# A change to a kernel

A Trainium2 kernel in raw Bass. Each change is traced through the code before it is run; then its result is given, and at the end why.

## The inputs

From the reference program:

~~~python
D_MODEL = 1024
BATCH = 1
SEQ = 256
DEPTH = 2
N_A = DEPTH // 2
N_B = DEPTH - N_A
N_META = 16
POOL_WINDOWS = (2, 4, 8, 16)
N_POOL_GROUPS = len(POOL_WINDOWS)
POOL_GROUP_DIM = D_MODEL // N_POOL_GROUPS
MAX_WINDOW = max(POOL_WINDOWS)
N_HEADS = 8
QK_NOPE_DIM = 128
QK_ROPE_DIM = 64
V_HEAD_DIM = 128
Q_LORA_RANK = 384
KV_LORA_RANK = 256
ROPE_THETA = 10000.0
ATTN_SCALE = (QK_NOPE_DIM + QK_ROPE_DIM) ** -0.5
Q_BLOCK = 128
N_EXPERT_GROUPS = 4
EXPERTS_PER_GROUP = 8
N_EXPERTS = N_EXPERT_GROUPS * EXPERTS_PER_GROUP
TOP_K_IN_GROUP = 2
D_EXPERT = 256
MOE_GROUP_ROWS = 256
RMS_EPS = 1e-6
NEG_INF = -1e30
D_FF = 2816
NORM_EPS = 1e-6
NSA_HEADS = 8
NSA_KV_HEADS = 2
NSA_GROUP = NSA_HEADS // NSA_KV_HEADS
NSA_HEAD_DIM = 64
CMP_BLOCK = 32
CMP_STRIDE = 16
SEL_BLOCK = 64
SEL_TOPK = 16
WINDOW = 512
FORCE_SCORE = 1e4
SSD_HEADS = 16
SSD_HEAD_DIM = 64
SSD_D_INNER = SSD_HEADS * SSD_HEAD_DIM
SSD_GROUPS = 2
SSD_STATE = 128
SSD_CONV = 4
SSD_CHUNK = 128
SSD_NORM_EPS = 1e-5
def setup_inputs(seed=0):
    out = dict(first_inputs(seed))
    for name, value in second_inputs(seed + 1).items():
        if name != "x":
            out[name + "_2"] = value
    return out
def setup_inputs(seed=0):
    import zlib
    import numpy as np
    out = dict(_drawn_inputs(seed))
    spreads = {}
    factors = {'b_q_norm': 3.362,
     'router_g_bias': 3.202,
     'a_cmp_pe_k_2': 191.128,
     'a_cmp_pe_v_2': 8.0,
     'c_w1_2': 8.0,
     'c_w2_2': 8.0,
     'c_ln_b_2': 5.739,
     'c_k_k_2': 7.438}
    for name, (base, spread) in spreads.items():
        noise = np.random.default_rng([zlib.crc32(name.encode()), seed]).standard_normal(out[name].shape)
        drawn = base * np.exp(spread * noise) if base else spread * noise
        out[name] = __import__('jax').numpy.asarray(drawn.astype(out[name].dtype))
    for name, factor in factors.items():
        out[name] = (out[name] * factor).astype(out[name].dtype)
    return out
~~~

## The kernel

This version passes the check below. Parts that the changes do not touch are left out, as marked.

~~~python
import math
from contextlib import ExitStack
import numpy as np
import concourse.bass as bass
from concourse import mybir
F32 = mybir.dt.float32
F32R = mybir.dt.float32r
ALU = mybir.AluOpType
ACT = mybir.ActivationFunctionType
AX = mybir.AxisListType.X
P = 128
D = 1024
KT = D // P
SEQ = 256
N_META = 16
L1 = SEQ + N_META
Q_TILES_1 = [(0, 128), (128, 128), (256, 16)]
# ... lines 18 to 30 left out
N_EXP = N_GROUPS * PER_GROUP
TURNS = N_EXP // 4
D_EXP = 256
CAP = 32
# ... lines 35 to 62 left out
C_IOTA = C_RWK + 2 * RC
C_HSEL = C_IOTA + 8
C_TWO = C_HSEL + 2
C_QUART = C_TWO + N_GROUPS + N_EXP
C_SLOT = C_QUART + 1
C_SINH = C_SLOT + CAP
C_TAIL = C_SINH + L1
C_END = C_TAIL + N_META
# ... lines 71 to 109 left out
SLOTS = 8
UNIT = 2048
# ... lines 112 to 169 left out
EXTRA = 6
# ... lines 171 to 247 left out
        self.sem = nc.alloc_semaphore(name)
# ... lines 249 to 252 left out
    def at(self, n):
        return self.sem, self.base + n
    def one(self):
        self.given += 1
        return self.sem, 1
# ... lines 258 to 262 left out
class Stream:
# ... lines 264 to 267 left out
        self.units, at = [], {}
# ... lines 269 to 281 left out
    def assign(self):
        self.slot, self.before, self.turn = [], [], []
        used, turns = [s - SLOTS for s in range(SLOTS)], [0] * (SLOTS + EXTRA)
# ... lines 285 to 321 left out
class Core:
    def __init__(self, nc, ins):
# ... lines 324 to 329 left out
        self.cst = nc.alloc_sbuf_tensor("cst", [P, C_END], F32)
        self.vec = nc.alloc_sbuf_tensor("vec", [P, VEC_ROWS], F32)
        self.stream = Stream(nc, ins)
        self.ps = nc.alloc_psum_tensor("ps", [P, 8, 512], F32)
        self.small = nc.alloc_sbuf_tensor("small", [P, 8], F32)
# ... lines 335 to 346 left out
    def fullest(self, engine, count):
        return engine.value_load(count[0:1, 0:1], min_val=0, max_val=L1)
    def con(self, at, n=P):
        return self.cst[:, at:at + n]
    def col(self, name, i=0, n=1):
        at = VEC_AT[name] + i
# ... lines 353 to 356 left out
def rms_norm(K, src, dst, gain, eps=1e-6, add_to=None, factor=1.0):
# ... lines 358 to 362 left out
    with nc.Block() as block:
# ... lines 364 to 383 left out
        def _(dve):
# ... lines 385 to 389 left out
            last = nc.vector.tensor_tensor(dst, dst, K.rs[:, 1:2, 0:T].to_broadcast([P, n, T]), ALU.mult)
# ... lines 391 to 396 left out
        self.name, self.x, self.store, self.T, self.token_tiles, self.by, self.after, self.onto = name, x, store, T, tiles, by, after, onto
# ... lines 398 to 404 left out
class Linears:
    def __init__(self, K, group):
        self.K, self.group = K, group
        self.loads = [(g, b) for g in group for b in range(len(g.loads))]
    def run(self, before={}, banks=8):
        K, nc, S = self.K, self.K.nc, self.K.stream
# ... lines 411 to 414 left out
        for i, (g, b) in enumerate(self.loads):
# ... lines 416 to 424 left out
        with nc.Block() as block:
# ... lines 426 to 429 left out
            def _(pe):
                before.get("tensor", lambda pe: None)(pe)
                seen = set()
                for n, (i, (at, cw, tile)) in enumerate(tiles):
# ... lines 434 to 444 left out
                    for k in range(g.nk):
                        wk = S.buf(units[i])[:, k * wide + at:k * wide + at + cw]
                        if g.token_tiles:
                            t0, tn = g.token_tiles[tile]
                            mm = nc.tensor.matmul(K.ps[0:tn, n % banks, 0:cw], g.x(k, t0, tn), wk, start=k == 0, stop=k == g.nk - 1)
# ... lines 450 to 452 left out
            def take(eng, by):
                for n, (i, (at, cw, tile)) in enumerate(tiles):
# ... lines 455 to 474 left out
def pool_mixer(K):
    nc, I, S = K.nc, K.ins, K.stream
    gt = KT // POOL_G
    band_unit, w_unit = S.take("pool_band"), S.take("pool_w")
    with ExitStack() as ctx:
        def sb(name, shape):
            return ctx.enter_context(nc.sbuf_tensor(name, shape, F32))
        rest, st = sb("pool_rest", [N_META, D]), sb("pool_st", [P, 3, 3])
        scaled_band = sb("pool_scaled_band", [P, POOL_G * (2 * REACH + N_META)])
        flat = lambda b: b[:].rearrange("p k t -> p (k t)")
        rows = flat(K.xn)[:, 0:2 * D].rearrange("p (i n) -> p i n", i=2)
        junk = flat(K.sq)[:, 0:2 * D].rearrange("p (i n) -> p i n", i=2)
        pooled = K.sq
        whole, edge = POOL_G * REACH, POOL_G * N_META
        parts = [(P, 0, whole), (P, whole, whole), (N_META, 2 * whole, edge)]
# ... lines 490 to 498 left out
        def _(sp):
            sp.dma_start(rows[:, 0], I["rows"][0:P * D].rearrange("(p n) -> p n", p=P)).then_inc(*head.dma())
            sp.dma_start(rest[:], I["rows_rest"].rearrange("(p n) -> p n", p=N_META)).then_inc(*tail.dma())
            sp.dma_start(rows[:, 1], I["rows"][P * D:].rearrange("(p n) -> p n", p=P)).then_inc(*tail.dma())
# ... lines 503 to 506 left out
            sp.dma_start(K.cst[:], I["constants"].rearrange("(p n) -> p n", p=P)).then_inc(*given.dma())
# ... lines 508 to 510 left out
        def _(pe):
            def mix(g):
                for m in range(gt):
                    f = g * gt + m
                    col = slice(f * P, (f + 1) * P)
# ... lines 516 to 520 left out
                    nc.tensor.matmul(out(SEQ, L1), rest[:, col], scaled_band[0:N_META, 2 * whole + g * N_META:2 * whole + (g + 1) * N_META],
# ... lines 522 to 540 left out
        def _(act):
# ... lines 542 to 545 left out
            for part, (n, x) in enumerate(((N_META, rest[:]), (P, rows[:, 1]))):
                link(act, K.act_step, nc.scalar.activation(junk[0:n, 1], x, ACT.Square, accum_out=st[0:n, 0, 2 - part:3 - part]))
            act.wait_ge(*squared_v.at(1))
            nc.scalar.activation(st[:, 1], st[:, 0], ACT.Sqrt, bias=eps, scale=1.0 / D).then_inc(*rooted.one())
# ... lines 550 to 559 left out
        def _(dve):
            for i, e in enumerate(EPS):
# ... lines 562 to 594 left out
def first_of(dve, K, mask, score, top):
    nc, n = K.nc, mask.shape[2]
    iota = K.con(C_IOTA + 8 - n, n).rearrange("p (a n) -> p a n", a=1).to_broadcast([P, 3, n])
    link(dve, K.dve_step, nc.vector.tensor_tensor(score, mask, iota, ALU.mult))
    link(dve, K.dve_step, nc.vector.reduce_max(top, score, AX))
    link(dve, K.dve_step, nc.vector.tensor_tensor(mask, score, top.to_broadcast([P, 3, n]), ALU.is_equal))
def moe(K, layer, gain):
    nc, S = K.nc, K.stream
    with ExitStack() as ctx:
        def sb(name, shape, dt=F32):
# ... lines 605 to 611 stand in the diff
        x_taken, xl_made = K.sig("x_taken"), K.sig("xl_made")
        routing = route(K, layer, ctx, gain, small, gate, pos, count, (xh, xl, xr), counted, placed, priced, x_taken, xl_made)
        gu_done, dn_done = K.sig("experts_gu_done"), K.sig("experts_dn_done")
        gu, dn = {}, {}
        for what, j in MOE_ORDER:
# ... lines 617 to 623 left out
        in_slots = experts_in_slots(K, layer, ctx, gate, pos, (xh, xl, xr), placed, x_taken, xl_made, gu, dn, gu_done, dn_done)
        over_all = experts_over_all(K, layer, ctx, small, in_slots["room"], in_slots["first_taken"], gate, priced, gu, dn, gu_done, dn_done)
        block = ctx.enter_context(nc.Block())
        @block.sync
        def _(sp):
            S.advance(sp)
        @block.tensor
        def _(pe):
            routing["tensor"](pe)
            pe.wait_ge(*counted.at(1))
            fullest = K.fullest(pe, count)
            in_slots["tensor_first"](pe)
            with pe.If(fullest > CAP):
                over_all["tensor"](pe)
            with pe.Else():
                in_slots["tensor"](pe)
        @block.scalar
        def _(act):
            routing["scalar"](act)
            act.wait_ge(*counted.at(1))
            fullest = K.fullest(act, count)
            in_slots["scalar_first"](act)
            with act.If(fullest > CAP):
                over_all["scalar"](act)
            with act.Else():
                in_slots["scalar"](act)
        @block.vector
        def _(dve):
            routing["vector"](dve, in_slots["vector_first"])
            dve.wait_ge(*counted.at(1))
            fullest = K.fullest(dve, count)
            in_slots["vector_second"](dve)
            with dve.If(fullest > CAP):
                over_all["vector"](dve)
            with dve.Else():
                in_slots["vector"](dve)
        gu_done.given += KT * TURNS
        dn_done.given += 4 * TURNS
        S.extra = None
def route(K, layer, ctx, gain, small, gate, pos, count, x, counted, placed, priced, x_taken, xl_made):
    nc, S_ = K.nc, K.stream
    nr = N_GROUPS + N_EXP
    xh, xl, xr = x
    def sb(name, shape):
        return ctx.enter_context(nc.sbuf_tensor(f"{name}_{layer}", shape, F32))
# ... lines 669 to 681 left out
    def tensor(pe):
# ... lines 683 to 693 left out
        def turn(n):
            half, i = divmod(n, 3)
            t0, tn = Q_TILES_1[i]
            for k in range(4):
                mm = nc.tensor.transpose(K.ps[0:tn, n, k * P:(k + 1) * P], K.xn[:, 4 * half + k, t0:t0 + tn], K.con(C_ID))
# ... lines 699 to 701 left out
        for i, (t0, tn) in enumerate(Q_TILES_1):
            mm = nc.tensor.matmul(K.ps[0:tn, 7, AT + i:AT + i + 1], sums[:, t0:t0 + tn], K.con(C_QUART, 1), start=True, stop=True)
        mm.then_inc(*by_tokens.one())
        pe.wait_ge(*logits_out.at(1))
        for i, (t0, tn) in enumerate(Q_TILES_1):
            mm = nc.tensor.matmul(K.ps[0:tn, 6, AT + i * nr:AT + (i + 1) * nr], lgT[:, t0:t0 + tn], K.con(C_TWO, nr), start=True, stop=True)
# ... lines 708 to 711 left out
        for j, (t0, kn_) in enumerate(Q_TILES_1):
            mm = nc.tensor.matmul(K.ps[0:1, 7, 3 * N_EXP:4 * N_EXP], K.cst[0:kn_, C_ONE:C_ONE + 1], mask[0:kn_, j], start=j == 0, stop=j == 2)
        for i in range(3):
            for j in range(i + 1):
                kn_ = Q_TILES_1[j][1]
                before = K.cst[0:kn_, C_TRI:C_TRI + P] if j == i else K.cst[0:kn_, C_ONE:C_ONE + P]
                mm = nc.tensor.matmul(K.ps[:, 7, i * N_EXP:(i + 1) * N_EXP], before, mask[0:kn_, j], start=j == 0, stop=j == i)
        mm.then_inc(*found.one())
    def scalar(act):
# ... lines 721 to 727 stand in the diff
            nc.scalar.activation(K.sq[:, k], K.h[:, k], ACT.Square).then_inc(*squared.one())
        act.wait_ge(*summed.at(1))
        nc.scalar.copy(sums, K.ps[:, 7, 0:L1]).then_inc(*sums_out.one())
        act.wait_ge(*by_tokens.at(2))
        eps = EPS.index(1e-6)
        nc.scalar.activation(small[:, 0:2, 20:21].rearrange("p i a -> p (i a)"), K.ps[:, 7, AT:AT + 2], ACT.Sqrt, bias=K.eps[:, eps:eps + 1], scale=1.0 / D)
        nc.scalar.activation(small[0:N_META, 2, 20:21], K.ps[0:N_META, 7, AT + 2:AT + 3], ACT.Sqrt, bias=K.eps[0:N_META, eps:eps + 1],
                             scale=1.0 / D).then_inc(*rooted.one())
# ... lines 736 to 738 left out
        last.then_inc(*x_taken.one())
        act.wait_ge(*ex.at(1))
        nc.scalar.activation(small[:, :, 4:8], small[:, :, 0:4], ACT.Exp).then_inc(*exd.one())
        for n in range(3, 6):
            last = take(n)
        last.then_inc(*x_taken.one())
        act.wait_ge(*ex.at(2))
        nc.scalar.activation(small[:, :, 57:58], small[:, :, 56:57], ACT.Exp).then_inc(*exd.one())
    def vector(dve, build_first):
# ... lines 748 to 750 left out
        S = lambda a, b: small[:, :, a:b]
        groups = lambda ap: ap.rearrange("p t (g e) -> p t g e", g=N_GROUPS)
        of_group = S(12, 16).rearrange("p t (g e) -> p t g e", e=1).to_broadcast([P, 3, N_GROUPS, PER_GROUP])
        in_group = lambda a: S(a, a + PER_GROUP).rearrange("p t (g e) -> p t g e", g=1).to_broadcast([P, 3, N_GROUPS, PER_GROUP])
        for k in range(KT):
            v.tensor_scalar(K.xn[:, k], K.h[:, k], gain[:, k:k + 1], None, ALU.mult).then_inc(*scaled.one())
        do(v.memset(small[:], 1.0))
# ... lines 758 to 765 left out
        for i, (t0, tn) in enumerate(Q_TILES_1):
            last = v.scalar_tensor_tensor(out=lg[0:tn, i], in0=K.ps[0:tn, 6, AT + i * nr:AT + (i + 1) * nr], scalar=small[0:tn, i, 21:22], in1=bias[0:tn],
# ... lines 768 to 772 left out
        v.tensor_tensor(S(0, 4), G, S(8, 9).to_broadcast([P, 3, 4]), ALU.subtract).then_inc(*ex.one())
        do(v.tensor_tensor(S(12, 16), G, S(8, 9).to_broadcast([P, 3, 4]), ALU.is_equal))
# ... lines 775 to 778 left out
        do(v.tensor_tensor(S(40, 48), S(24, 32), S(10, 11).to_broadcast([P, 3, 8]), ALU.is_equal))
# ... lines 780 to 782 left out
        v.tensor_tensor(S(56, 57), S(11, 12), S(10, 11), ALU.subtract).then_inc(*ex.one())
        do(v.tensor_tensor(S(48, 56), S(24, 32), S(11, 12).to_broadcast([P, 3, 8]), ALU.is_equal))
        first_of(dve, K, S(48, 56), S(32, 40), S(9, 10))
        do(v.tensor_tensor(S(24, 32), S(40, 48), S(48, 56), ALU.add))
        v.tensor_tensor(groups(mask[:]), in_group(24), of_group, ALU.mult).then_inc(*chosen.one())
# ... lines 788 to 796 stand in the diff
        do(v.reduce_max(small[0:1, 0, 63:64], K.ps[0:1, 7, 3 * N_EXP:4 * N_EXP], AX))
        v.tensor_copy(count[:], small[0:1, 0, 63:64]).then_inc(*counted.one())
        v.tensor_tensor(pos[:], K.ps[:, 7, 0:3 * N_EXP].rearrange("p (t e) -> p t e", t=3), mask[:], ALU.mult).then_inc(*placed.one())
        dve.wait_ge(*placed.at(1))
        build_first(dve, 0)
        dve.wait_ge(*x_taken.at(2))
# ... lines 803 to 809 left out
        do(v.tensor_tensor(S(32, 40), S(40, 48), S(61, 62).to_broadcast([P, 3, 8]), ALU.mult))
        do(v.tensor_tensor(S(24, 32), S(48, 56), S(62, 63).to_broadcast([P, 3, 8]), ALU.mult))
        do(v.tensor_tensor(S(32, 40), S(32, 40), S(24, 32), ALU.add))
        v.tensor_tensor(groups(gate[:]), in_group(32), of_group, ALU.mult).then_inc(*priced.one())
        dve.wait_ge(*priced.now())
    return {"tensor": tensor, "scalar": scalar, "vector": vector}
def experts_in_slots(K, layer, ctx, gate, pos, x, placed, x_taken, xl_made, gu, dn, gu_done, dn_done):
    nc, S = K.nc, K.stream
    ET = D_EXP // P
# ... lines 819 to 825 stand in the diff
    hidT = sb("slot_hidT", [P, 2, ET, P])
    yt = sb("slot_y", [P, 2, D])
    s = lambda name: Signal(nc, f"slot_{name}_{layer}")
    sel_made, gated_made, x_made, xg_a, xg_v = s("sel"), s("gated"), s("x_made"), s("xg_a"), s("xg_v")
    spread_made, spread_taken = s("spread"), s("spread_out")
# ... lines 831 to 855 stand in the diff
            for t, (t0, tn) in enumerate(Q_TILES_1):
                mm = nc.tensor.transpose(K.ps[:, 3, t0:t0 + tn], gated[0:tn, i % 2, t], K.cst[0:tn, C_ID:C_ID + tn])
            mm.then_inc(spread_made.sem, 1)
        def gate_up(i, ks):
            for k in ks:
                pe.wait_ge(*S.arrived(gu[KT * i + k]))
                w = S.buf(gu[KT * i + k])
                for j in range(4):
                    R = slice(j * CAP, (j + 1) * CAP)
                    mm = nc.tensor.matmul(K.ps[R, i % 2, :], xg[:, i % 2, k, R], w[:, j * 512:(j + 1) * 512],
                                          start=k == 0, stop=k == KT - 1, tile_position=(0, j * CAP))
                mm.then_inc(gu_done.sem, 1)
        def turn_hidden(i):
            pe.wait_ge(hid_made.sem, i + 1)
            pe.wait_ge(xg_a.sem, min(i + 2, TURNS))
# ... lines 871 to 873 left out
        def down(i):
            pe.wait_ge(hidT_made.sem, i + 1)
            for half in range(2):
                if i:
                    pe.wait_ge(y_taken.sem, 2 * i - 1 + half)
                for k in range(ET):
                    u = dn[4 * i + 2 * half + k]
                    pe.wait_ge(*S.arrived(u))
                    for j in range(4):
                        R = slice(j * CAP, (j + 1) * CAP)
                        mm = nc.tensor.matmul(K.ps[R, 4 + half, :], hidT[:, i % 2, k, R], S.buf(u)[:, j * 512:(j + 1) * 512],
                                              start=k == 0, stop=k == ET - 1, tile_position=(0, j * CAP))
                    mm.then_inc(dn_done.sem, 1)
                if half == 0 and i == TURNS - 1:
                    by_token(i, range(0, 4))
        def by_token(i, ms):
            pe.wait_ge(y_taken.sem, 2 * i + 1 + ms[0] // 4)
            pe.wait_ge(spread_taken.sem, i + 1)
            for m in ms:
                if KT * i + m >= 2:
                    pe.wait_ge(added.sem, KT * i + m - 1)
# ... lines 895 to 916 stand in the diff
                by_token(i - 1, range(0, 4))
            gate_up(i, (7,))
            if i:
                by_token(i - 1, range(4, KT))
        turn_hidden(TURNS - 1)
        down(TURNS - 1)
        by_token(TURNS - 1, range(4, KT))
    def scalar(act, first=False):
        def take_x(i):
# ... lines 926 to 932 stand in the diff
                act.wait_ge(*gu_done.at(KT * i))
                nc.scalar.activation(sil[:, (i - 1) % 2], K.ps[:, (i - 1) % 2, 0:D_EXP], ACT.Silu).then_inc(silu_made.sem, 1)
# ... lines 935 to 941 stand in the diff
                nc.scalar.copy(spread[:, i % 2], K.ps[:, 3, 0:L1]).then_inc(spread_taken.sem, 1)
    def vector(dve, first=0):
        v = nc.vector
        slots = lambda ap: ap.rearrange("p (e c) -> p e c", c=CAP)
        column = lambda ap, tn: ap.rearrange("p (e a) -> p e a", a=1).to_broadcast([tn, 4, CAP])
        def choose(i):
            if i >= 2:
                dve.wait_ge(spread_made.sem, i - 1)
            for t, (t0, tn) in enumerate(Q_TILES_1):
                iota = K.cst[0:tn, C_SLOT:C_SLOT + CAP].rearrange("p (a c) -> p a c", a=1).to_broadcast([tn, 4, CAP])
                to = sel[:, i % 2, t] if t < 2 else selr[:, i % 2]
                last = v.tensor_tensor(slots(to), iota, column(pos[0:tn, t, 4 * i:4 * i + 4], tn), ALU.is_equal)
            last.then_inc(sel_made.sem, 1)
        def price(i):
            dve.wait_ge(sel_made.sem, i + 1)
            for t, (t0, tn) in enumerate(Q_TILES_1):
                chosen = sel[:, i % 2, t] if t < 2 else selr[:, i % 2]
                last = v.tensor_tensor(slots(gated[0:tn, i % 2, t]), slots(chosen), column(gate[0:tn, t, 4 * i:4 * i + 4], tn), ALU.mult)
            last.then_inc(gated_made.sem, 1)
        def take_x(i):
# ... lines 962 to 974 stand in the diff
                dve.wait_ge(silu_made.sem, i)
# ... lines 976 to 982 stand in the diff
                price(i + 2)
            if i:
                for m in range(KT):
                    dve.wait_ge(back.sem, KT * (i - 1) + m + 1)
                    v.tensor_tensor(K.h[:, m], K.h[:, m], K.ps[:, 6 + m % 2, 0:L1], ALU.add).then_inc(added.sem, 1)
    return {"tensor": tensor, "scalar": scalar, "vector": vector, "tensor_first": lambda pe: tensor(pe, True),
            "scalar_first": lambda act: scalar(act, True), "vector_first": lambda dve, i: vector(dve, 1),
            "vector_second": lambda dve: vector(dve, 2), "room": yt, "first_taken": (xg_a, xg_v)}
def experts_over_all(K, layer, ctx, small, room, first_taken, gate, priced, gu, dn, gu_done, dn_done):
    nc, S = K.nc, K.stream
    ET = D_EXP // P
    def sb(name, shape):
        return ctx.enter_context(nc.sbuf_tensor(f"{name}_{layer}", shape, F32))
# ... lines 996 to 1000 left out
    gu_made, hid_made, d_made, d_taken = sg("gu_made"), sg("hid_made"), sg("d_made"), sg("d_taken")
    silu_made, gated = sg("silu_made"), sg("gated")
    gate_up_ready = lambda i, j: (gu_made.sem, 3 * i + j + 1) if j < 3 else gu_done.at(KT * (i + 1))
    downs = [(i, half, j, m) for i in range(TURNS) for half in range(2) for j in range(4) for m in range(4)]
# ... lines 1005 to 1011 stand in the diff
            mm = nc.tensor.transpose(K.ps[0:N_EXP, 7, t0:t0 + tn], gate[0:tn, i], K.cst[0:tn, C_ID:C_ID + tn])
        mm.then_inc(turned.sem, 1)
        pe.wait_ge(copied.sem, 1)
        def gate_up(i, j):
# ... lines 1016 to 1018 left out
            nc.tensor.matmul(K.ps[:, 7, 0:L1], K.cst[0:N_EXP, C_ID + e:C_ID + e + 1].to_broadcast([N_EXP, P]), gT[:],
# ... lines 1020 to 1031 left out
        for n, (i, half, j, m) in enumerate(downs):
# ... lines 1033 to 1052 left out
    def vector(dve):
# ... lines 1054 to 1058 left out
        def hidden(e):
            dve.wait_ge(gate_spread.sem, e + 1)
            dve.wait_ge(*gate_up_ready(*divmod(e, 4)))
            for m in range(ET):
                dve.wait_ge(silu_made.sem, ET * e + m + 1)
                nc.vector.tensor_tensor(sil[:, e % 2, m], sil[:, e % 2, m], K.ps[:, 7, 0:L1], ALU.mult).then_inc(gated.sem, 1)
                dve.wait_ge(gated.sem, ET * e + m + 1)
                nc.vector.tensor_tensor(hid[:, e % 4, m], sil[:, e % 2, m], K.ps[:, 2 + m, 0:L1], ALU.mult).then_inc(hid_made.sem, 1)
        for n, (i, half, j, m) in enumerate(downs):
# ... lines 1068 to 1093 left out
def project_heads(K, oT):
    nc, S = K.nc, K.stream
    parts, half_unit, n = 3, UNIT // 2, KT // 2
    with ExitStack() as ctx:
        def sb(label, shape):
            return ctx.enter_context(nc.sbuf_tensor(label, shape, F32R))
# ... lines 1100 to 1105 left out
        halves = [slice(0, half_unit), slice(half_unit, UNIT)]
# ... lines 1107 to 1111 left out
        def _(pe):
            for m in range(KT):
                u, odd = divmod(m, 2)
                for k in range(HEADS):
# ... lines 1116 to 1119 left out
                    w = slice(k * 256 + odd * P, k * 256 + (odd + 1) * P)
# ... lines 1121 to 1126 left out
        def _(act):
            def round_half(u, j):
# ... lines 1129 to 1131 left out
                nc.scalar.copy(wh[:, u % parts, halves[j]], S.buf(units[u])[:, halves[j]]).then_inc(*w_high.one())
            round_half(0, 0)
            for k in range(HEADS):
                nc.scalar.copy(oh[:, k], oT[:, k]).then_inc(*x_high.one())
# ... lines 1136 to 1140 left out
        def _(dve):
            def remainder(u, j):
                dve.wait_ge(*w_high.at(2 * u + j + 1))
                nc.vector.tensor_tensor(wl[:, u % parts, halves[j]], S.buf(units[u])[:, halves[j]], wh[:, u % parts, halves[j]],
                                        ALU.subtract).then_inc(*w_split.one())
# ... lines 1146 to 1149 left out
            for k in range(HEADS):
                dve.wait_ge(*x_high.at(k + 1))
                nc.vector.tensor_tensor(ol[:, k], oT[:, k], oh[:, k], ALU.subtract).then_inc(*x_split.one())
# ... lines 1153 to 1165 left out
def mla_heads(K, oT):
    nc, S = K.nc, K.stream
# ... lines 1168 to 1173 left out
    with ExitStack() as ctx:
        def sb(name, shape):
            return ctx.enter_context(nc.sbuf_tensor(name, shape, F32))
# ... lines 1177 to 1197 left out
        last_of = [max(f for f, t in enumerate(tiles) if t[0] == p) + 1 for p in range(4)]
# ... lines 1199 to 1213 left out
        def _(pe):
# ... lines 1215 to 1222 left out
            def fill(f):
# ... lines 1224 to 1227 left out
                if what == "kn":
                    pe.wait_ge(*S.arrived(uk))
                    for k in range(2):
                        mm = nc.tensor.matmul(K.ps[:, bank, 0:L1], S.buf(uk)[:, k * D + h * P:k * D + (h + 1) * P], cn[:, k], start=k == 0, stop=k == 1)
                elif what == "v":
                    t0, tn = Q_TILES_1[i]
                    pe.wait_ge(*S.arrived(uv[p // 2]))
                    for k in range(2):
                        at = k * 512 + p % 2 * 256
                        mm = nc.tensor.matmul(K.ps[0:tn, bank, 0:256], cn[:, k, t0:t0 + tn], S.buf(uv[p // 2])[:, at:at + 256], start=k == 0, stop=k == 1)
# ... lines 1238 to 1329 left out
        def _(act):
            def root(summed, bank, scale, to, made):
                act.wait_ge(*summed.at(1))
                nc.scalar.activation(to, K.ps[:, bank, 0:L1], ACT.Sqrt, bias=K.eps[:, 0:1], scale=scale).then_inc(*made.one())
            def store(f):
# ... lines 1335 to 1339 left out
                if what == "v":
                    tn = Q_TILES_1[i][1]
# ... lines 1342 to 1380 left out
        def _(dve):
# ... lines 1382 to 1425 left out
            for u in range(n + 3):
                if u < n:
# ... lines 1428 to 1430 left out
                    ps, to = K.ps[:, u % 2], Sc[:, u % 3]
# ... lines 1432 to 1471 left out
class PostNorm:
    def __init__(self, K, gain, factor):
        self.K, self.gain, self.grow = K, gain, factor ** -2
# ... lines 1475 to 1482 left out
        nc, K = self.K.nc, self.K
# ... lines 1484 to 1490 left out
    def scalar(self, act):
        nc, K = self.K.nc, self.K
        eps = EPS.index(self.grow * 1e-6)
        for t in range(2):
            act.wait_ge(*self.made.at(t + 1))
            link(act, K.act_step, nc.scalar.activation(self.junk[:, t].rearrange("p (b n) -> p b n", b=2), self.bank(t), ACT.Square, accum_out=self.ss[:, 0, t:t + 1]))
            nc.scalar.activation(self.ss[:, 1, t:t + 1], self.ss[:, 0, t:t + 1], ACT.Sqrt, bias=K.eps[:, eps:eps + 1],
                                 scale=self.grow / D).then_inc(*self.squared.one())
# ... lines 1499 to 1501 left out
        nc, K = self.K.nc, self.K
# ... lines 1503 to 1511 left out
def ffn(K, name, g_in, g_out):
    nc, S = K.nc, K.stream
# ... lines 1514 to 1516 left out
    with ExitStack() as ctx:
        def sb(label, shape, dt=F32):
            return ctx.enter_context(nc.sbuf_tensor(f"{label}_{K.next()}", shape, dt))
# ... lines 1520 to 1533 left out
        last = len(FF_ORDER) - 1
# ... lines 1535 to 1589 left out
        def _(act):
            def round_unit(n, part=None):
# ... lines 1592 to 1595 left out
                nc.scalar.copy(high[:, n % parts, at], S.buf(units[n])[:, at]).then_inc(*w_high.one())
# ... lines 1597 to 1604 left out
            nc.scalar.activation(K.rs[:, 0, 0:SEQ], K.ps[:, 7, 0:SEQ], ACT.Sqrt, bias=K.eps[:, 0:1], scale=1.0 / D).then_inc(*rooted.one())
# ... lines 1606 to 1621 left out
        def _(dve):
            def remainder(n, part=None):
# ... lines 1624 to 1626 left out
                nc.vector.tensor_tensor(low[:, s, at], S.buf(units[n])[:, at], high[:, s, at], ALU.subtract).then_inc(*w_split.one())
# ... lines 1628 to 1634 left out
            def times(b):
# ... lines 1636 to 1643 left out
                nc.vector.tensor_tensor(hidl[:, b % 8], hid[:, b % 2], hidh[:, b % 8], ALU.subtract).then_inc(*hid_made.one())
                dve.wait_ge(*hid_made.at(b + 1))
            remainder(0, 0)
            for k in range(KT):
                dve.wait_ge(*x_high.at(k + 1))
                nc.vector.scalar_tensor_tensor(out=XL[:, k], in0=K.h[:, k, 0:SEQ], scalar=g_in[:, k:k + 1], in1=XH[:, k],
                                               op0=ALU.mult, op1=ALU.subtract).then_inc(*x_split.one())
# ... lines 1651 to 1661 left out
def nsa_ssd(K, gain, post_gain):
# ... lines 1663 to 1666 left out
    with ExitStack() as outer:
        joined = outer.enter_context(nc.sbuf_tensor("joined", [P, 2, 512 + SSD_INNER], F32))
        with ExitStack() as ctx:
            def sb(name, shape):
                return ctx.enter_context(nc.sbuf_tensor(name, shape, F32))
# ... lines 1672 to 1675 left out
            with ExitStack() as inner:
                qkv = inner.enter_context(nc.sbuf_tensor("qkv", [P, 8, SEQ], F32))
                xbc = inner.enter_context(nc.sbuf_tensor("xbc", [P, XBC // P, SEQ], F32))
# ... lines 1679 to 1691 left out
def branches(K, X, qkv, tv, xbc, z, cv, rows, dta, acs, joined):
    nc, S = K.nc, K.stream
    scale = HD ** -0.5
    NT = XBC // P
# ... lines 1696 to 1699 left out
    half = CMP_STRIDE
# ... lines 1701 to 1706 left out
    with ExitStack() as ctx:
        def sb(name, shape):
            return ctx.enter_context(nc.sbuf_tensor(name, shape, F32))
# ... lines 1710 to 1730 left out
        gated, conv_done = K.sig("gated"), K.sig("pooled")
# ... lines 1732 to 1857 left out
        def _(act):
            def store(i):
                j, odd = divmod(i, 2)
                act.wait_ge(*fill_made.at(i + 1))
                to = xbc[:, i] if i < NT else z[:, odd, (j - NT // 2) * 256:(j - NT // 2 + 1) * 256]
                nc.scalar.copy(to, K.ps[:, 6 + odd, 0:SEQ]).then_inc(*fill_taken.one())
            act.wait_ge(*S.arrived(rows_unit))
            nc.scalar.copy(rows[:], S.buf(rows_unit)).then_inc(*rows_in.one())
# ... lines 1866 to 1869 left out
            nc.scalar.activation(gates[:], vg[:, :, 128:152], ACT.Sigmoid).then_inc(*gated.one())
# ... lines 1871 to 1880 left out
            for u in range(n + 1):
# ... lines 1882 to 1891 left out
                if u >= 1:
# ... lines 1893 to 1896 left out
                    nc.scalar.copy(PT[:, w % 2], K.ps[:, 2 + w % 2, 0:W]).then_inc(*t_taken.one())
# ... lines 1898 to 1900 left out
        def _(dve):
# ... lines 1902 to 1937 left out
            v.tensor_scalar(madd[:], M, 1.0, -NEG, ALU.subtract, ALU.mult).then_inc(*K.dve_step.one())
# ... lines 1939 to 1963 left out
            dve.wait_ge(*gated.at(1))
# ... lines 1965 to 1972 left out
            v.tensor_tensor(both(pc[:]), both(pc[:]), both(pst[:, :, :, 1:2]).to_broadcast([P, 16, N_CMP]), ALU.mult).then_inc(*far_ready.one())
# ... lines 1974 to 2008 left out
def project_joined(K, turn, place, n, name, gain):
    nc, S = K.nc, K.stream
    parts = 4
    with ExitStack() as ctx:
        def sb(label, shape):
            return ctx.enter_context(nc.sbuf_tensor(f"{label}_{K.next()}", shape, F32R))
        fh, fl = sb("feat_h", [P, n, SEQ]), sb("feat_l", [P, n, SEQ])
        wh, wl = sb("out_wh", [P, parts, D]), sb("out_wl", [P, parts, D])
        made, f_high, taken = K.sig("tile_made"), K.sig("x_high"), K.sig("tile_stored")
# ... lines 2018 to 2029 left out
        def _(pe):
            for m in range(n // 2):
                if m >= 4:
                    pe.wait_ge(*taken.at(m - 3))
# ... lines 2034 to 2040 left out
            for f in range(n - 2):
                pe.wait_ge(*taken.at(f // 2 + 1 if n > KT else n // 2))
# ... lines 2043 to 2047 left out
            pe.wait_ge(*taken.at(n // 2))
# ... lines 2049 to 2056 left out
        def _(act):
            def round_row(f):
# ... lines 2059 to 2061 left out
                nc.scalar.copy(wh[:, f % parts], rows(f)).then_inc(*w_high.one())
            round_row(0)
            for m in range(n // 2):
                act.wait_ge(*made.at(m + 1))
                to = place(fh, m)
                nc.scalar.copy(to, turned(to, m)).then_inc(*f_high.one())
# ... lines 2068 to 2073 left out
        def _(dve):
            def remainder(f):
                dve.wait_ge(*w_high.at(f + 1))
                nc.vector.tensor_tensor(wl[:, f % parts], rows(f), wh[:, f % parts], ALU.subtract).then_inc(*w_split.one())
            remainder(0)
            for m in range(n // 2):
                dve.wait_ge(*f_high.at(m + 1))
                to = place(fl, m)
                nc.vector.tensor_tensor(to, turned(to, m), place(fh, m), ALU.subtract).then_inc(*taken.one())
# ... lines 2083 to 2087 left out
def ssd_chunks(K, cv, z, dt, dta, acs, row, normw, joined):
# ... lines 2089 to 2094 left out
    with ExitStack() as ctx:
        def sb(name, shape):
            return ctx.enter_context(nc.sbuf_tensor(name, shape, F32))
# ... lines 2098 to 2109 left out
        xd_made, gated, rooted = K.sig("x_ready"), K.sig("gated"), K.sig("rooted")
# ... lines 2111 to 2172 left out
        def _(act):
# ... lines 2174 to 2176 left out
            def squares(c):
                act.wait_ge(*gated.at(c + 1))
# ... lines 2179 to 2183 left out
            for u in range(n):
                act.wait_ge(*s_ready.at(u + 1))
                nc.scalar.activation(seg[:, u % 3], seg[:, u % 3], ACT.Exp).then_inc(*e_made.one())
                if u < 2:
                    act.wait_ge(*made.at(4 + u))
                    nc.scalar.copy(xs[:, 1, 512 * u:512 * u + 512], K.ps[:, 4 + u]).then_inc(*xs_taken.one())
# ... lines 2190 to 2193 left out
        def _(dve):
# ... lines 2195 to 2206 left out
            def weigh(u):
                c, g, q = units[u]
                dve.wait_ge(*e_made.at(u + 1))
                v.tensor_tensor(seg[:, u % 3], seg[:, u % 3], cb[:, c, g:g + 1].to_broadcast([P, 4, P]), ALU.mult).then_inc(*ready.one())
            def skip(c):
                do(v.tensor_tensor(hp(xs[:, c]), hp(xs[:, c]), heads(row[:, 2]), ALU.mult))
            def gate(c):
# ... lines 2214 to 2218 left out
                v.tensor_tensor(xs[:, c], xs[:, c], z[:, c], ALU.mult).then_inc(*gated.one())
# ... lines 2220 to 2275 left out
        def sb(name, shape):
            return ctx.enter_context(nc.sbuf_tensor(name, shape, F32))
# ... lines 2278 to 2314 left out
        def sb(name, shape):
            return ctx.enter_context(nc.sbuf_tensor(name, shape, F32))
# ... lines 2317 to 2346 left out
        project.run(before={"vector": vector})
def rwkv_factors(K, mix_v, v, r, k, sg, a, kk, ar, cl):
    nc, S = K.nc, K.stream
# ... lines 2350 to 2352 left out
    with ExitStack() as ctx:
# ... lines 2354 to 2399 left out
        def _(act):
# ... lines 2401 to 2410 left out
            nc.scalar.copy(cl[:], ch(c2)[:, :, :, RC - 1]).then_inc(*cexp.one())
# ... lines 2412 to 2459 left out
def rwkv_scores(K, bt, kt, rk, kend, ar, bp, kp, sc, bon):
# ... lines 2461 to 2465 left out
    with nc.Block() as block:
# ... lines 2467 to 2500 left out
        def _(act):
            for n in range(1, 8, 2):
                act.wait_ge(*turned.at(n + 1))
                nc.scalar.copy((bp, kp)[n // 4][:, 2 * (n % 4):2 * (n % 4) + 2], K.ps[:, n].rearrange("p (s n) -> p s n", s=2)).then_inc(*taken_a.one())
# ... lines 2505 to 2521 left out
def rwkv_inverse(K, sc, v, kp, kv, turned, nv, room, room2):
    nc = K.nc
    with ExitStack() as ctx:
# ... lines 2525 to 2527 left out
        made, taken = K.sig("tile_made"), K.sig("tile_stored")
# ... lines 2529 to 2531 left out
        def _(pe):
            for j in range(2):
                for b in range(4):
                    if j:
                        pe.wait_ge(*taken.at(b + 1))
# ... lines 2537 to 2555 left out
        def _(act):
            for j in range(2):
                for b in range(4):
                    act.wait_ge(*made.at(4 * j + b + 1))
                    nc.scalar.copy(nv[j][:, 2 * b:2 * b + 2], K.ps[:, b].rearrange("p (s n) -> p s n", s=2)).then_inc(*taken.one())
                for c in range(4 * j, 4 + 3 * j):
                    act.wait_ge(*kv_made.at(4 + 3 * j))
                    of_q = K.ps[:, 4:8, c % 4 * P:(c % 4 + 1) * P].rearrange("p q (a i) -> p q a i", a=2)
                    nc.scalar.copy(kv[c].rearrange("p (a q) i -> p q a i", q=4), of_q).then_inc(*kv_taken.one())
# ... lines 2565 to 2578 left out
def rwkv_chunks(K, ar, cl, bp, kv, sc, tm, nv, y, room, room2):
    nc = K.nc
    with ExitStack() as ctx:
        S, Sd = (room2[:, j * KT * HD:(j + 1) * KT * HD].rearrange("p (f i) -> p f i", i=HD) for j in range(2))
# ... lines 2583 to 2630 left out
        def _(act):
            for c in range(N_RC):
                act.wait_ge(*sa_made.at(2 * c + 2))
                nc.scalar.copy(SA[:, P:2 * P], K.ps[:, 3, 0:P]).then_inc(*sa_ready_a.one())
# ... lines 2635 to 2661 left out
def rwkv_output(K, y, v, low, g, bon, tmp):
    nc, S = K.nc, K.stream
    n = 4 * N_RC
    with ExitStack() as ctx:
        def sb(name, shape):
            return ctx.enter_context(nc.sbuf_tensor(name, shape, F32))
# ... lines 2668 to 2703 left out
        def _(act):
            for b in range(4):
                act.wait_ge(*g_made.at(b + 1))
                nc.scalar.copy(g[:, 2 * b:2 * b + 2], K.ps[:, 2 * b:2 * b + 2, 0:QW]).then_inc(*g_taken.one())
# ... lines 2708 to 2712 left out
        def _(dve):
# ... lines 2714 to 2717 left out
            vv.tensor_tensor(Y, Y, wide(0), ALU.subtract).then_inc(*sq_in.one())
# ... lines 2719 to 2745 left out
    K = Core(nc, ins)
# ... lines 2747 to 2773 left out
~~~

## The check

Each version is built for the chip and then run in the instruction-level simulator with its race detector on. The run must end, and the outputs must be finite and agree with the reference within bounds. A version can fail by a data race, a semaphore race, a deadlock, NaN or inf, wrong values, a read of memory that it has not written, or a refusal by the build. The simulator fills memory that was never written with NaN and refuses most reads of bytes that still belong to an earlier tile.

## Change 1, to the kernel above

~~~diff
--- before.py
+++ after.py
@@ -605,7 +605,7 @@
             return ctx.enter_context(nc.sbuf_tensor(f"{name}_{layer}", shape, dt))
         gate, pos = sb("gate", [P, 3, N_EXP]), sb("pos", [P, 3, N_EXP])
         count = sb("count", [1, 1], mybir.dt.int32)
-        xh, xl, xr = sb("xh", [P, 2, D], F32R), sb("xl", [P, 2, D], F32R), sb("xr", [N_META, D])
+        xh, xl, xr = sb("xh", [P, 2, D], F32R), sb("xl", [P, 2, D], F32R), sb("xr", [N_META, 2, D], F32R)
         small = sb("small", [P, 3, 64])
         S.extra = sb("w_extra", [P, EXTRA, UNIT])
         counted, placed, priced = K.sig("counted"), K.sig("pos_ready"), K.sig("gates_ready")
@@ -721,7 +721,7 @@
         def take(n):
             half, i = divmod(n, 3)
             tn = Q_TILES_1[i][1]
-            to = (xh[:, i] if i < 2 else xr[:])[:, half * 512:(half + 1) * 512]
+            to = (xh[:, i] if i < 2 else xr[:, 0])[:, half * 512:(half + 1) * 512]
             act.wait_ge(*x_turned.at(n + 1))
             return nc.scalar.activation(to, K.ps[0:tn, n], ACT.Copy, scale=small[0:tn, i, 21:22])
         for k in range(KT):
@@ -788,9 +788,10 @@
         def low(half):
             at = slice(half * 512, (half + 1) * 512)
             for i in range(2):
-                last = v.scalar_tensor_tensor(out=xl[:, i, at], in0=K.ps[:, 3 * half + i], scalar=small[:, i, 21:22], in1=xh[:, i, at],
-                                              op0=ALU.mult, op1=ALU.subtract)
-            last.then_inc(*xl_made.one())
+                v.scalar_tensor_tensor(out=xl[:, i, at], in0=K.ps[:, 3 * half + i], scalar=small[:, i, 21:22], in1=xh[:, i, at],
+                                       op0=ALU.mult, op1=ALU.subtract)
+            v.scalar_tensor_tensor(out=xr[:, 1, at], in0=K.ps[0:N_META, 3 * half + 2], scalar=small[0:N_META, 2, 21:22], in1=xr[:, 0, at],
+                                   op0=ALU.mult, op1=ALU.subtract).then_inc(*xl_made.one())
         dve.wait_ge(*x_taken.at(1))
         low(0)
         dve.wait_ge(*found.at(1))
@@ -819,7 +820,7 @@
     xh, xl, xr = x
     def sb(name, shape, dt=F32):
         return ctx.enter_context(nc.sbuf_tensor(f"{name}_{layer}", shape, dt))
-    sel, selr, gated = sb("sel", [P, 2, 2, P], F32R), sb("sel_rest", [N_META, 2, P]), sb("sel_gated", [P, 2, 3, P])
+    sel, selr, gated = sb("sel", [P, 2, 2, P], F32R), sb("sel_rest", [N_META, 2, P], F32R), sb("sel_gated", [P, 2, 3, P])
     xg = sb("xg", [P, 2, KT, P])
     spread = sb("spread", [P, 2, L1])
     sil, hid = sb("slot_sil", [P, 2, D_EXP]), sb("slot_hid", [P, 2, D_EXP])
@@ -831,25 +832,32 @@
     silu_made, hid_made, hid_turned, hidT_made = s("silu"), s("hid"), s("turn"), s("hidT")
     y_taken, back, added = s("y_out"), s("back"), s("added")
     def tensor(pe, first=False):
-        def gather(i, halves):
+        def collect(to, k, turns):
+            f = slice(k * P, (k + 1) * P)
+            for t in range(2):
+                nc.tensor.matmul(to, xh[:, t, f], sel[:, turns, t], start=t == 0, stop=False)
+                nc.tensor.matmul(to, xl[:, t, f], sel[:, turns, t], start=False, stop=False)
+            nc.tensor.matmul(to, xr[:, 0, f], selr[:, turns], start=False, stop=False)
+            return nc.tensor.matmul(to, xr[:, 1, f], selr[:, turns], start=False, stop=True)
+        def gather_two():
+            pe.wait_ge(sel_made.sem, 2)
+            for half in range(2):
+                pe.wait_ge(*x_taken.at(half + 1))
+                pe.wait_ge(*xl_made.at(half + 1))
+                for k in range(4):
+                    mm = collect(K.ps[:, 1 + 3 * half + k // 2, k % 2 * 2 * P:(k % 2 + 1) * 2 * P].rearrange("p (b s) -> p b s", b=2), 4 * half + k, slice(0, 2))
+                    if k % 2:
+                        mm.then_inc(x_made.sem, 1)
+        def gather(i, half):
             pe.wait_ge(sel_made.sem, i + 1)
-            for half in halves:
-                if i == 0:
-                    pe.wait_ge(*x_taken.at(half + 1))
-                    pe.wait_ge(*xl_made.at(half + 1))
-                if half == 0 and i >= 2:
-                    pe.wait_ge(hidT_made.sem, i - 1)
-                if half == 1 and i >= 1:
-                    pe.wait_ge(xg_v.sem, i)
-                if half == 1 and i >= 2:
-                    pe.wait_ge(spread_taken.sem, i - 1)
-                for k in range(4):
-                    f, to = (4 * half + k) * P, K.ps[:, 2 + half, k * P:(k + 1) * P]
-                    for t in range(2):
-                        nc.tensor.matmul(to, xh[:, t, f:f + P], sel[:, i % 2, t], start=t == 0, stop=False)
-                        nc.tensor.matmul(to, xl[:, t, f:f + P], sel[:, i % 2, t], start=False, stop=False)
-                    mm = nc.tensor.matmul(to, xr[:, f:f + P], selr[:, i % 2], start=False, stop=True)
-                mm.then_inc(x_made.sem, 1)
+            if half == 0:
+                pe.wait_ge(hidT_made.sem, i - 1)
+            else:
+                pe.wait_ge(xg_v.sem, i)
+                pe.wait_ge(spread_taken.sem, i - 1)
+            for k in range(4):
+                mm = collect(K.ps[:, 2 + half, k * P:(k + 1) * P], 4 * half + k, i % 2)
+            mm.then_inc(x_made.sem, 1)
         def turn_gates(i):
             pe.wait_ge(gated_made.sem, i + 1)
             pe.wait_ge(xg_v.sem, min(i + 2, TURNS))
@@ -895,22 +903,25 @@
                 nc.tensor.matmul(K.ps[:, 6 + m % 2, 0:L1], yt[:, i % 2, m * P:(m + 1) * P], spread[:, i % 2],
                                  start=True, stop=True).then_inc(back.sem, 1)
         if first:
-            gather(0, (0, 1))
+            gather_two()
             return
         for i in range(TURNS):
-            pe.wait_ge(xg_a.sem, i + 1)
-            pe.wait_ge(xg_v.sem, i + 1)
+            pe.wait_ge(xg_a.sem, max(i + 1, 2))
+            if i:
+                pe.wait_ge(xg_v.sem, i + 1)
             gate_up(i, (0, 1))
             if i:
                 turn_hidden(i - 1)
             gate_up(i, (2, 3))
             if i:
                 down(i - 1)
-            if i + 1 < TURNS:
-                gather(i + 1, (0,))
+            if 0 < i < TURNS - 1:
+                gather(i + 1, 0)
+            if i == 0:
+                pe.wait_ge(xg_v.sem, 2)
             gate_up(i, (4, 5))
-            if i + 1 < TURNS:
-                gather(i + 1, (1,))
+            if 0 < i < TURNS - 1:
+                gather(i + 1, 1)
             gate_up(i, (6,))
             turn_gates(i)
             if i:
@@ -926,7 +937,9 @@
             act.wait_ge(x_made.sem, 2 * i + 1)
             nc.scalar.copy(xg[:, i % 2, 0:4], K.ps[:, 2].rearrange("p (k s) -> p k s", k=4)).then_inc(xg_a.sem, 1)
         if first:
-            take_x(0)
+            for n in range(2):
+                act.wait_ge(x_made.sem, n + 1)
+                nc.scalar.copy(xg[:, :, 2 * n:2 * n + 2], K.ps[:, 1 + n].rearrange("p (k b s) -> p b k s", k=2, b=2)).then_inc(xg_a.sem, 1)
             return
         for i in range(TURNS + 1):
             if i:
@@ -935,7 +948,7 @@
                 for half in range(2):
                     act.wait_ge(*dn_done.at(4 * i - 2 + 2 * half))
                     nc.scalar.copy(yt[:, (i - 1) % 2, half * 512:(half + 1) * 512], K.ps[:, 4 + half]).then_inc(y_taken.sem, 1)
-            if i + 1 < TURNS:
+            if 0 < i < TURNS - 1:
                 take_x(i + 1)
             if i < TURNS:
                 act.wait_ge(spread_made.sem, i + 1)
@@ -962,13 +975,19 @@
             dve.wait_ge(x_made.sem, 2 * i + 2)
             v.tensor_copy(xg[:, i % 2, 4:8], K.ps[:, 3].rearrange("p (k s) -> p k s", k=4)).then_inc(xg_v.sem, 1)
         if first == 1:
-            choose(0)
+            for t, (t0, tn) in enumerate(Q_TILES_1):
+                iota = K.cst[0:tn, C_SLOT:C_SLOT + CAP].rearrange("p (b e c) -> p b e c", b=1, e=1).to_broadcast([tn, 2, 4, CAP])
+                at = pos[0:tn, t, 0:8].rearrange("p (b e a) -> p b e a", b=2, a=1).to_broadcast([tn, 2, 4, CAP])
+                to = sel[:, :, t] if t < 2 else selr[:]
+                last = v.tensor_tensor(to.rearrange("p b (e c) -> p b e c", c=CAP), iota, at, ALU.is_equal)
+            last.then_inc(sel_made.sem, 2)
             return
         if first == 2:
-            take_x(0)
+            for n in range(2):
+                dve.wait_ge(x_made.sem, n + 3)
+                v.tensor_copy(xg[:, :, 4 + 2 * n:6 + 2 * n], K.ps[:, 4 + n].rearrange("p (k b s) -> p b k s", k=2, b=2)).then_inc(xg_v.sem, 1)
             return
         price(0)
-        choose(1)
         price(1)
         for i in range(TURNS + 1):
             if i:
@@ -976,7 +995,7 @@
                 v.tensor_tensor(hid[:, (i - 1) % 2], sil[:, (i - 1) % 2], K.ps[:, (i - 1) % 2, D_EXP:2 * D_EXP], ALU.mult).then_inc(hid_made.sem, 1)
                 dve.wait_ge(hid_turned.sem, i)
                 v.tensor_copy(hidT[:, (i - 1) % 2], K.ps[:, 2, 0:ET * P].rearrange("p (m c) -> p m c", m=ET)).then_inc(hidT_made.sem, 1)
-            if i + 1 < TURNS:
+            if 0 < i < TURNS - 1:
                 take_x(i + 1)
             if i + 2 < TURNS:
                 choose(i + 2)
@@ -1005,7 +1024,7 @@
     def tensor(pe):
         pe.wait_ge(*priced.at(1))
         for taken in first_taken:
-            pe.wait_ge(taken.sem, 1)
+            pe.wait_ge(taken.sem, 2)
         for i, (t0, tn) in enumerate(Q_TILES_1):
             nc.tensor.matmul(K.ps[:, 6, t0:t0 + tn], small[0:tn, i, 21:22].to_broadcast([tn, P]), K.cst[0:tn, C_ID:C_ID + tn], start=True, stop=True)
         for i, (t0, tn) in enumerate(Q_TILES_1):
~~~

### Trace

1. The hunks in order.
- `xr` goes from `[N_META, D]` F32 to `[N_META, 2, D]` F32R, which is 4 KiB more per partition.
- `take` in `route` writes `xr[:, 0]`.
- `low` gains a third operation per half, reading bank 2 or 5 and writing `xr[:, 1]`; `xl_made` moves to it.
- `selr` becomes F32R.
- `gather` splits into `collect`, `gather_two` (turns 0 and 1; banks 1, 2, 4, 5; four `x_made` increments) and `gather(i, half)` (banks 2, 3).
- The waits of the PE loop change, and its gathers run only for `0 < i < TURNS - 1`.
- ACT's first takes read banks 1 and 2; DVE's read banks 4 and 5.
- `build_first` makes both selections and adds 2 to `sel_made`; `choose(1)` goes.
- `over_all` waits for 2 instead of 1.

2. Who writes `xr[:, 0]` and `xr[:, 1]` before they are read? `take(2)` and `take(5)` write the two column halves of `xr[:, 0]`, and `x_taken` reaches 1 after n = 2 and 2 after n = 5. `low(0)` follows `dve.wait_ge(*x_taken.at(1))`, and reads bank 2, rows 0:16, and `xr[:, 0, 0:512]`. The call of `low(1)` is not printed, but `dve.wait_ge(*x_taken.at(2))` stands right before the omission. The new operation has one PSUM tensor and one SBUF tensor, both at partition 0, plus a pointer scalar. It keeps the shape of the `xl` operation beside it and obeys the limit of one PSUM tensor input. PE waits for both signals in each half.

3. May `gather_two` overwrite banks 1, 2, 4 and 5? The transposes `turn(n)` filled banks 0 to 5. Half 0 writes `1 + 0 + k//2`, so banks 1 and 2, after `x_taken` 1 and `xl_made` 1. By then ACT has read banks 0 to 2 and DVE has read 0 and 1, and bank 2 through the new last operation that carries the increment. Half 1 writes banks 4 and 5 after the second values. While half 0 runs, ACT and DVE may be reading 3, 4 and 5, which are other banks. No shared access remains.

4. Two accumulation groups share a bank: k = 0 in columns 0:256, k = 1 in 256:512. Does the second `start` spoil the first? The Trainium skill's page on PSUM says a first matmul clears bits, not data, over the bank. Group k = 0 has already issued its `stop`, and TensorE matmuls complete in program order, so its sums stay. Each output is 256 fp32 columns, within one bank.

5. Shapes of `collect`. `sel[:, slice(0, 2), t]` is `[128, 2, 128]`; `to` is `[128, 2, 128]` with column `k%2*256 + b*128 + s`. The rest uses 16 rows: `xr[:, 0, f]` is `[16, 128]` and `selr[:, turns]` is `[16, 2, 128]`, both F32R. The sum is the four terms of two tiles plus high and low of the rest, start on the first only, stop on the last. With 0/1 selections, high plus low restores the value as it did for the full tiles.

6. The combined selection on DVE. `iota` and `at` are `[tn, 2, 4, 32]`; the output is `sel[:, :, t]` split likewise. Three free dimensions fit: `groups(mask[:])` with `in_group` and `of_group` has three as well, and the skill's three 3-D patterns cover it. `pos[.., 0:8]` splits as experts 4b + e, the same as `4 * i:4 * i + 4` for i = 0 and 1. `dve.wait_ge(*placed.at(1))` stands before the call.

7. `last.then_inc(sel_made.sem, 2)` is an increment of 2 by a compute instruction. The skill's overview gives 1 as the compute step; whether a builder refuses 2 is not shown. Arithmetic: `price(0)` wants 1, `price(1)` and `gather_two` want 2, `choose(2)` makes 3, and `gather(2, ..)` wants 3. All of them come from DVE, so no different increments compete. A residual doubt stays open.

8. The `x_made` counts. Bank 1 gives 1, bank 2 gives 2, bank 4 gives 3, bank 5 gives 4. ACT waits n + 1 for bank 1 + n; DVE waits n + 3 for bank 4 + n. ACT writes `xg[:, :, 0:2]` and `[2:4]`, DVE `[4:6]` and `[6:8]`, permuted `p b k s`, matching the columns in step 5. Turn 2 then raises 5 and 6, and `take_x(2)` wants 5 and 6. Turn 7 ends at 16, wanted by `take_x(7)`. `xg_a` and `xg_v` are 2 after the first part and i + 1 after turn i.

9. PE by hand. i = 0: `xg_a >= 2`, `gate_up(0)` on k 0 to 3 into bank 0 (old readers closed by step 3), then `xg_v >= 2`, k 4 to 6. `turn_gates(0)` writes bank 3 with `xg_v >= min(2, 8)`; bank 3's routing readers were covered by `x_taken` 2 and `xl_made` 2. i = 1: bank 1 is free because `xg_a >= 2`. `turn_hidden(0)` writes bank 2 after `xg_a >= 2`, so ACT has emptied it. `down(0)` writes banks 4 and 5 with no `y_taken` wait, but PE has already passed `xg_v >= 2`, so DVE has emptied them. `gather(2, 0)` waits `hidT_made >= 1`, freeing bank 2; `gather(2, 1)` waits `xg_v >= 2` and `spread_taken >= 1`, freeing bank 3.

10. Middle and last. i = 4: `gather(5, 0)` waits `hidT_made >= 4`, which `turn_hidden(3)` earlier in the same trip feeds. i = 6 gathers turn 7. i = 7 gathers nothing, and waits for `xg_a` and `xg_v` of 8. ACT and DVE use the same condition, so the takes match.

11. Could trips block? DVE i = 0 skips a take and `choose(2)` waits `spread_made >= 1`, from `turn_gates(0)`, which needs `price(0)` and `xg_v >= 2`, both earlier on DVE. DVE i = 1: `take_x(2)` needs `x_made` 6; PE's `gather(2, 1)` needs `spread_taken` 1 from ACT trip 0, and `sel_made` 3 from DVE trip 0. Then `choose(3)` needs `spread_made` 2, after that gather. No cycle. Reuse of `sel[:, 1]` by `choose(3)` comes after `turn_gates(1)`, so after `gather_two`. Overwriting `xg[:, 0]` follows `gather(2, ..)`, issued after all of `gate_up(0)`.

12. The other branch: `first_taken` waits 2, and `scalar_first` and `vector_second`, outside the `If`, each raise 2. Unchanged `price` reads `selr` as F32R, as it read `sel`.

13. Space: `xr` grows by 4 KiB in every partition, since a 16-row tensor reserves all 128. `w_extra` alone is 48 KiB, and the stream slots and several other allocations are not printed, so a total cannot be formed. This is the main uncertainty.

14. Weighing: no race, miscount or cycle was found. The riskiest new access is `down(0)` into banks 4 and 5, closed by `pe.wait_ge(xg_v.sem, 2)`. Remaining risk is a build refusal over space or over the increment of 2. The forecast is a pass.

Verdict before the run: it passes the check (chance of passing: 73 in 100).

### Result

The version passed the check. It also gave the right result on a Trainium2 chip.

## Why change 1 passed

A near version failed with a data race:

~~~text
PsumBankConflict: PSUM bank conflict (core 0): PE WRITE(ps) and the earlier Activation READ(ps) both use PSUM bank 2, partitions 0-31, and nothing orders them: the earlier instruction is Activation instruction #30 and engine PE is only synchronized with Activation instructions through #29.
Prior Instruction I-4298 : ACT TensorCopy wait:S[slot_x_made_0]>=2 out=[dt.float32@xg_0_set+256:[[2048, 128], [1024, 2], [1, 256]]] in=[dt.float32@ps_set+1024:[[4096, 128], [128, 2], [256, 2], [1, 128]]]  update:S[slot_xg_a_0]++1
[cut]
~~~

From that version to this one:

~~~diff
--- before.py
+++ after.py
@@ -634,5 +634,5 @@
             fullest = K.fullest(pe, count)
             in_slots["tensor_first"](pe)
-            with pe.If(fullest > 0):
+            with pe.If(fullest > CAP):
                 over_all["tensor"](pe)
             with pe.Else():
@@ -644,5 +644,5 @@
             fullest = K.fullest(act, count)
             in_slots["scalar_first"](act)
-            with act.If(fullest > 0):
+            with act.If(fullest > CAP):
                 over_all["scalar"](act)
             with act.Else():
@@ -654,5 +654,5 @@
             fullest = K.fullest(dve, count)
             in_slots["vector_second"](dve)
-            with dve.If(fullest > 0):
+            with dve.If(fullest > CAP):
                 over_all["vector"](dve)
             with dve.Else():
@@ -1025,5 +1025,5 @@
         pe.wait_ge(*priced.at(1))
         for taken in first_taken:
-            pe.wait_ge(taken.sem, 1)
+            pe.wait_ge(taken.sem, 2)
         for i, (t0, tn) in enumerate(Q_TILES_1):
             nc.tensor.matmul(K.ps[:, 6, t0:t0 + tn], small[0:tn, i, 21:22].to_broadcast([tn, P]), K.cst[0:tn, C_ID:C_ID + tn], start=True, stop=True)
~~~

The likeliest break was the handover from `in_slots` to `over_all`. Each engine's first take used to be one copy and one increment, so a wait for 1 covered it. Now ACT copies bank 1 and then bank 2, and DVE bank 4 and then bank 5; each copy adds 1. The version keeps this right with `pe.wait_ge(taken.sem, 2)` in `over_all`. The other branch has `pe.wait_ge(xg_a.sem, max(i + 1, 2))` and `pe.wait_ge(xg_v.sem, 2)`.

The near version's `fullest > 0` should send any run with a positive count into `over_all`, and its wait was 1. The message names Activation #30, which waits `slot_x_made_0` >= 2 and reads from element 1024 of `ps`: at 512 per bank, bank 2, so the second copy (n = 1). PE was ordered only through #29, likely the first copy. The PE write is not named; likely it is `over_all`'s gate and up product, whose DVE readers use `K.ps[:, 2 + m, 0:L1]`; its own lines are left out.

The rule comes from the message, and the Trainium skill's PSUM page agrees: two engines must not touch one bank and quadrant unordered. No printed result says whether the passing run, or the chip run, enters `over_all`.

The trace in hindsight. Step 12 decided the point that the near version tests: "`first_taken` waits 2" and each engine "outside the `If`, each raise 2". Recounted, that holds: two copies per engine, one increment each. Step 12 did not trace which banks `over_all` overwrites, and those matmuls are left out. Steps 3, 8 and 9 close the other branch.

The result settles step 7's doubt, the increment of 2 on `sel_made`, and step 13's, space: the version built and ran. Step 13 rested on unprinted allocations. Step 14 chose `down(0)` as the riskiest access; its closing line holds.

To carry over. When a first PSUM evacuation is split into more copies and more increments, recount every wait on that semaphore, including those in the branch that is seldom taken, against the last copy and not the first.
